# A change to a kernel

A Trainium2 kernel in raw Bass. Each change is traced through the code before it is run; then its result is given, and at the end why.

## The inputs

From the reference program:

~~~python
D_MODEL = 1024
BATCH = 1
SEQ = 2048
DEPTH = 1
CHUNK = 64
WINDOW = 128
WIN_CHUNKS = WINDOW // CHUNK
A_HEADS = 8
A_KV_HEADS = 2
A_HEAD_DIM = 64
A_GROUP = A_HEADS // A_KV_HEADS
A_WIDTH = A_HEADS * A_HEAD_DIM
A_KV_WIDTH = A_KV_HEADS * A_HEAD_DIM
B_HEADS = 4
B_KEY_DIM = 64
B_VAL_DIM = 128
B_QK_WIDTH = B_HEADS * B_KEY_DIM
B_WIDTH = B_HEADS * B_VAL_DIM
B_GATE_RANK = 16
B_GATE_NORM = 16.0
N_BRANCHES = 2
RMS_EPS = 1e-6
NEG_INF = -1e30
SPLIT_SIZES = (A_WIDTH, A_KV_WIDTH, A_KV_WIDTH, A_WIDTH,
               B_QK_WIDTH, B_QK_WIDTH, B_WIDTH, B_WIDTH,
               B_GATE_RANK, N_BRANCHES * D_MODEL)
D_IN = (A_WIDTH + 2 * A_KV_WIDTH + A_WIDTH + 2 * B_QK_WIDTH + 2 * B_WIDTH
        + B_GATE_RANK + N_BRANCHES * D_MODEL)
kernel_name = "hybrid_swa_sink_gla_adaln"
_drawn_inputs = setup_inputs
def setup_inputs(seed: int = 0) -> dict:
    key = jax.random.key(seed)
    ks = jax.random.split(key, 14)
    f32 = jnp.float32
    x = jax.random.normal(ks[0], (BATCH, SEQ, D_MODEL), f32)
    c = jax.random.normal(ks[1], (BATCH, D_MODEL), f32)
    ada_w = jax.random.normal(ks[2], (DEPTH, D_MODEL, 3 * D_MODEL), f32) * (0.5 * D_MODEL ** -0.5)
    ada_b = jax.random.normal(ks[3], (DEPTH, 3 * D_MODEL), f32) * 0.02
    norm_g = 1.0 + 0.02 * jax.random.normal(ks[4], (DEPTH, D_MODEL), f32)
    w_in = jax.random.normal(ks[5], (DEPTH, D_MODEL, D_IN), f32) * (D_MODEL ** -0.5)
    w_alpha = jax.random.normal(ks[6], (DEPTH, B_GATE_RANK, B_QK_WIDTH), f32) * (B_GATE_RANK ** -0.5)
    b_alpha = jax.random.normal(ks[7], (DEPTH, B_QK_WIDTH), f32) * 0.1
    sinks = jax.random.normal(ks[8], (DEPTH, A_HEADS), f32) * 0.5
    head_norm_g = 1.0 + 0.02 * jax.random.normal(ks[9], (DEPTH, B_VAL_DIM), f32)
    w_branch_a = jax.random.normal(ks[10], (DEPTH, A_WIDTH, D_MODEL), f32) * (A_WIDTH ** -0.5)
    w_branch_b = jax.random.normal(ks[11], (DEPTH, B_WIDTH, D_MODEL), f32) * (B_WIDTH ** -0.5)
    w_out = jax.random.normal(ks[12], (DEPTH, D_MODEL, D_MODEL), f32) * (D_MODEL ** -0.5)
    final_norm_g = 1.0 + 0.02 * jax.random.normal(ks[13], (D_MODEL,), f32)
    return {"x": x, "c": c, "ada_w": ada_w, "ada_b": ada_b, "norm_g": norm_g,
            "w_in": w_in, "w_alpha": w_alpha, "b_alpha": b_alpha, "sinks": sinks,
            "head_norm_g": head_norm_g, "w_branch_a": w_branch_a, "w_branch_b": w_branch_b,
            "w_out": w_out, "final_norm_g": final_norm_g}
def setup_inputs(seed=0):
    import zlib
    import numpy as np
    out = dict(_drawn_inputs(seed))
    spreads = {}
    factors = {'ada_b': 5.238,
     'norm_g': 8.0,
     'b_alpha': 8.0,
     'sinks': 8.0,
     'head_norm_g': 29.23,
     'final_norm_g': 7.645}
    for name, (base, spread) in spreads.items():
        noise = np.random.default_rng([zlib.crc32(name.encode()), seed]).standard_normal(out[name].shape)
        drawn = base * np.exp(spread * noise) if base else spread * noise
        out[name] = __import__('jax').numpy.asarray(drawn.astype(out[name].dtype))
    for name, factor in factors.items():
        out[name] = (out[name] * factor).astype(out[name].dtype)
    return out
~~~

## The kernel

This version passes the check below. Parts that the changes do not touch are left out, as marked.

~~~python
import numpy as np
import concourse.bass as bass
from concourse import mybir
P = 128
D = 1024
SEQ = 2048
NT = 512
TILES = SEQ // NT
KB_D = D // P
TB = NT // P
CHUNK = 64
A_HEADS, A_GROUP, A_DIM = 8, 4, 64
# ... lines 13 to 16 left out
MASKED = 1e33
SINK_SCALE = 8.0
RSQRT_MAGIC = 0x5F3759DF
QA, KA, VA, GA, QB, KB, VB, GB, ZA, ZM = 0, 512, 640, 768, 1280, 1536, 1792, 2304, 2816, 2832
PANELS = [
    ("w_in", [(QA, 512)]),
    ("w_in", [(KA, 256), (QB, 256)]),
    ("w_in", [(GA, 512)]),
    ("w_in", [(KB, 256), (ZA, RANK)]),
    ("w_in", [(VB, 512)]),
# ... lines 27 to 36 left out
P_QA, P_KVQ, P_GA, P_KZ, P_VB, P_GB = range(6)
P_ZM = (6, 7, 9, 10)
P_BR = (8, 11)
P_OUT = (12, 13)
SLOTS = 4 * len(PANELS)
DUOS = 4 * len(PANELS)
RING = 7
# ... lines 44 to 49 stand in the diff
          final_g, ada_b_row, ident_in, suffix_in, chunks_in, dist_in, out):
    F32, F32R, I32 = mybir.dt.float32, mybir.dt.float32r, mybir.dt.int32
    ACT, ALU, AX = mybir.ActivationFunctionType, mybir.AluOpType, mybir.AxisListType
    KIB = 1024
    cursor = [(nc.sbuf_base + 63) // 64 * 64]
    def place(name, shape, dt=F32, at=None):
        size = 4 * int(np.prod(shape[1:]))
        offset = cursor[0] if at is None else at
        if at is None:
            cursor[0] += (size + 31) // 32 * 32
        return nc.alloc_sbuf_tensor_at(name, shape, dt, offset=offset)
    def region(kib):
        at = cursor[0]
        cursor[0] += kib * KIB
        return at
    r_h, r_y, r_qv, r_hi, r_lo = region(32), region(32), region(16), region(16), region(16)
    h_hi = place("h_hi", [P, KB_D, NT], F32R, at=r_h)
    h_lo = place("h_lo", [P, KB_D, NT], F32R, at=r_h + 16 * KIB)
# ... lines 68 to 71 left out
    res = place("res", [P, TB, D], at=r_y)
    squares = place("squares", [P, D], at=r_y + 16 * KIB)
# ... lines 74 to 77 left out
    xn = place("xn", [P, TB, D], at=r_qv)
# ... lines 79 to 81 left out
    qbT = place("qbT", [P, 2, NT], at=r_lo)
    kb = place("kb", [P, TB, 256], at=r_lo + 4 * KIB)
    la = place("la", [P, TB, 256], at=r_lo + 8 * KIB)
    lscr = place("lscr", [P, TB, 256], at=r_lo + 12 * KIB)
    m_lo = place("m_lo", [P, KB_D, NT], F32R, at=r_lo)
    ada_ss = [place(f"ada_ss{k}", [P, 2 * D], at=(r_h if k < 4 else r_y) + 8 * KIB * (k % 4)) for k in range(KB_D)]
    ada_gt = [place(f"ada_gt{k}", [P, D], at=r_hi + 4 * KIB * k) for k in range(KB_D)]
    w_split = place("w_split_hi", [P, RING, 2, 512], F32R)
    w_split_lo = place("w_split_lo", [P, RING, 2, 512], F32R)
    stage = [place(f"stage{i}", [P, 2, 512]) for i in range(STAGES)]
    kT = place("kT", [P, CHUNK + NT])
# ... lines 93 to 95 left out
    ident = place("ident", [P, P])
    suffix = place("suffix", [P, P])
    chunks = place("chunks", [P, 2])
    gate_row = place("gate_row", [P, D])
    final_row = place("final_row", [P, D])
# ... lines 101 to 110 stand in the diff
        a = used[0]
        used[0] += n
# ... lines 113 to 119 stand in the diff
    rs_x, rs_o, rs_f = cell(4), cell(16), cell(4)
    rs_m, rs_t = cell(16), cell(16)
# ... lines 122 to 124 left out
    acc = [psum(f"acc{i}", [P, 512]) for i in range(2)]
    ps_s = psum("ps_s", [P, 4, 256])
# ... lines 127 to 137 stand in the diff
        m_plain m_hi_ready m_ready res_ready res_squared result_ready
# ... lines 139 to 150 stand in the diff
     m_plain, m_hi_ready, m_ready, res_ready, res_squared, result_ready,
     dve_step, act_step, pool_step, pe_turn, pool_turn) = (S[n] for n in names)
    CONSTS = 12
    def may_fill(t, f):
        return t * (FILLS // 2) + (f // 2 + 1)
    def filled(t, f):
        return t * FILLS + (f + 1)
    def w_src(panel, duo):
        matrix = PANELS[panel][0]
        if matrix == "w_br":
            return (w_br_a if duo < 2 else w_br_b), 2 * P * (duo % 2)
        return (w_in if matrix == "w_in" else w_out), 2 * P * duo
# ... lines 163 to 196 stand in the diff
                    pool.wait_ge(stage_loaded[s], t * (16 * loads_tile[s]) + 16 * loads_upto[d])
                    pool.wait_ge(w_used, t * DUOS + (d + 1))
                    pool.sem_inc(pool_turn, 1)
                    if d // 4 == P_QA:
                        def split_as(z, k):
                            return z[:, r, k, :].rearrange("p (j g e) -> p j g e", g=2, j=4)
                        parts = [(split_as(w_split, k), split_as(w_split_lo, k),
                                  stage[s][:, k, :].rearrange("p (g j e) -> p j g e", g=2, j=4)) for k in range(2)]
                    else:
                        parts = [(w_split[:, r, :, :n], w_split_lo[:, r, :, :n], stage[s][:, :, :n])]
# ... lines 207 to 209 left out
                    pool.wait_ge(pool_step, t * DUOS + (d + 1))
                    for hi, lo, raw in parts:
                        last = nc.gpsimd.tensor_tensor(lo, raw, hi.bitcast(F32), ALU.subtract)
                    last.then_inc(w_ready, 1)
# ... lines 214 to 246 stand in the diff
                    mm(o, a_hi, b_lo, start=False, stop=False)
                    return first, mm(o, a_lo, b_hi, start=False, stop=stop)
                def weights(panel, k, cols):
                    r = (4 * panel + k // 2) % RING
                    return w_split[:, r, k % 2, cols], w_split_lo[:, r, k % 2, cols]
                def fill(f, panel, ks, first, last_fill, step, ready=None):
                    pe.wait_ge(acc_free[f % 2], may_fill(t, f))
# ... lines 254 to 260 stand in the diff
                        if first and k == 0:
                            product.then_inc(w_used, 1)
# ... lines 263 to 266 left out
                    last.then_inc(acc_full, 1)
                def transposed(panel, f, c0, b, ks, first, last_fill, ready=None):
                    b_hi, b_lo = b
                    def step(k, start, stop):
                        w_hi, w_lo = weights(panel, k, slice(c0, c0 + P))
                        return three(acc[f % 2][:], w_hi, w_lo, b_hi[:, k, :], b_lo[:, k, :], start, stop)
                    fill(f, panel, ks, first, last_fill, step, ready)
                def by_token(panel, f, i, n, a, first, last_fill, ready=None):
                    a_hi, a_lo = a
                    tok = slice(i * P, (i + 1) * P)
                    def step(k, start, stop):
                        w_hi, w_lo = weights(panel, k, slice(0, n))
                        return three(acc[f % 2][:, :n], a_hi[:, k, tok], a_lo[:, k, tok], w_hi, w_lo, start, stop)
                    fill(f, panel, ks_all, first, last_fill, step, ready)
                def evacuated(f):
                    pe.wait_ge(acc_free[f % 2], may_fill(t, f) + 1)
                ks_all = list(range(KB_D))
                h = (h_hi, h_lo)
                def dense(s):
                    panel, b = s // 4, s % 4
                    f = first_fill(s)
                    first, last_fill = b == 0, b == 3
# ... lines 289 to 305 stand in the diff
                        transposed(panel, f, b * P, h, ks_all, first, last_fill)
                    elif panel in P_BR:
# ... lines 308 to 313 left out
                    else:
                        by_token(panel, f, b, 512, (m_hi, m_lo), first, last_fill,
                                 ready=(m_ready, lambda k: k + 1, True) if panel == P_OUT[0] and first else None)
# ... lines 317 to 322 stand in the diff
                    else:
                        pe.wait_ge(scores_read, t * 8 + u)
                    rows = slice(g * A_DIM, (g + 1) * A_DIM)
                    for j in range(A_GROUP):
# ... lines 327 to 334 stand in the diff
                    for half, c0 in ((0, P), (1, 0)):
                        for j in range(A_GROUP):
                            last = nc.tensor.transpose(ps_t[:, half, j * P:(j + 1) * P],
                                                       probs[:, u % 2, j, c0:c0 + P], ident[:])
                    last.then_inc(ptrans_full, 1)
# ... lines 340 to 346 stand in the diff
                    pe.wait_ge(ptrans_dve, t * 8 + (u + 1))
                    vc = slice(g * A_DIM, (g + 1) * A_DIM)
# ... lines 349 to 353 left out
                def y_transpose(n):
# ... lines 355 to 360 left out
                    src = ya if n < 4 else yb
# ... lines 362 to 402 left out
                def read_state(i):
# ... lines 404 to 409 left out
                    pe.sem_inc(pe_turn, 1)
                    for c2 in range(2):
                        tok = slice(i * P + c2 * CHUNK, i * P + (c2 + 1) * CHUNK)
# ... lines 413 to 416 left out
                                      qbT[rows, hp, tok], state[rows, (2 * i + c2) % 4, hp * P:(hp + 1) * P],
                                      start=True, stop=True)
# ... lines 419 to 430 stand in the diff
                        decay_logits()
                    if s == 19:
# ... lines 433 to 435 left out
                        key_values(s - 20)
                    if 21 <= s < 25:
# ... lines 438 to 451 stand in the diff
                if t is None:
                    dve.wait_ge(dve_step, steps[0])
                else:
                    dve.wait_ge(dve_step, t * DVE_TILE + (DVE_BEFORE + steps[0]))
# ... lines 456 to 485 stand in the diff
            V.memset(zaT[:], 1.0)
# ... lines 487 to 512 stand in the diff
            with dve.Fori(0, TILES) as t:
                def freed(f):
                    dve.wait_ge(acc_free[f % 2], may_fill(t, f) + 1)
                def gate(f, b, out_):
                    dve.wait_ge(gate_tanh, t * 8 + (b + 1))
                    V.scalar_tensor_tensor(out_, tmp[:, b % 2, :], 1.0, acc[f % 2][:], ALU.add, ALU.mult
                                           ).then_inc(acc_free[f % 2], 1)
                def bias_and_max(u):
                    pair, g, b = u // 2, u % 2, u % 2
                    dve.wait_ge(scores_full, t * 8 + (u + 1))
                    for j in range(A_GROUP):
                        slope = 2.0 ** -(A_GROUP * g + j + 1)
                        last = V.scalar_tensor_tensor(probs[:, b, j, CHUNK:256], dist[:, 1 if pair else 0, :],
                                                      -SINK_SCALE * slope, ps_s[:, j, 0:WIN], ALU.mult, ALU.add)
                    last.then_inc(scores_read, 1)
                    dve.wait_ge(scores_read, t * 8 + (u + 1))
                    link(V.tensor_reduce(out=maxs[:, u, :], in_=probs[:, b, :, CHUNK:256], op=ALU.max, axis=AX.X), t)
                    link(V.tensor_tensor(maxs[:, u, :], maxs[:, u, :], sink8[:, 4 * g:4 * g + 4], ALU.max), t)
                    V.tensor_tensor(esink[:, u, :], sink8[:, 4 * g:4 * g + 4], maxs[:, u, :], ALU.subtract)
                    V.tensor_scalar(nmax[:, u, :], maxs[:, u, :], -1.0 / SINK_SCALE, None, ALU.mult).then_inc(negmax, 1)
# ... lines 533 to 539 left out
                def scale_and_gate(u):
# ... lines 541 to 544 left out
                    for j in range(A_GROUP):
                        cols = slice((A_GROUP * g + j) * A_DIM, (A_GROUP * g + j + 1) * A_DIM)
# ... lines 547 to 549 left out
                def y_low(n):
                    dve.wait_ge(yT_hi_ready, t * 8 + (n + 1))
                    V.scalar_tensor_tensor(y_lo[:, n, :], ps_t[:, n % 2, :], 0.5 if n < 4 else half_g,
                                           y_hi[:, n, :].bitcast(F32), ALU.mult, ALU.subtract).then_inc(yT_ready, 1)
                def update_state(i):
                    dve.wait_ge(kv_full, t * 4 + (i + 1))
                    for c2 in range(2):
                        ch = 2 * i + c2
                        for hp in range(2):
                            cols = slice(hp * P, (hp + 1) * P)
# ... lines 560 to 562 left out
                                                          ALU.mult, ALU.add)
                        if c2 == 0:
# ... lines 565 to 570 stand in the diff
                        freed(first_fill(4 * P_ZM[2 * q + 1] + 2))
                        freed(first_fill(4 * P_ZM[2 * q + 1] + 3))
                    if n >= 2:
                        dve.wait_ge(m_ready, t * 8 + (n - 1))
                    dve.wait_ge(acc_full, filled(t, f))
                    V.scalar_tensor_tensor(tmp[:, j % 2, :], gate_a[:, j, :], 1.0, acc[f % 2][:], ALU.add, ALU.mult
                                           ).then_inc(acc_free[f % 2], 1)
                    dve.wait_ge(acc_full, filled(t, f + 1))
                    V.scalar_tensor_tensor(tmp2[:, j % 2, :], gate_b[:, j, :], 1.0, acc[(f + 1) % 2][:], ALU.add, ALU.mult
                                           ).then_inc(acc_free[(f + 1) % 2], 1)
                    freed(f)
                    freed(f + 1)
                    V.tensor_tensor(tmp[:, j % 2, :], tmp[:, j % 2, :], tmp2[:, j % 2, :], ALU.add).then_inc(m_plain, 1)
                    dve.wait_ge(m_hi_ready, t * 8 + (n + 1))
                    V.tensor_tensor(m_lo[:, n, :], tmp[:, j % 2, :], m_hi[:, n, :].bitcast(F32), ALU.subtract
                                    ).then_inc(m_ready, 1)
                for s in range(SLOTS):
# ... lines 588 to 590 left out
                    if panel == P_KVQ and b < 2 or panel == P_KZ:
                        dve.wait_ge(acc_full, filled(t, f))
# ... lines 593 to 599 stand in the diff
                    if panel == P_GA:
                        gate(f, b, ya[:, b, :])
# ... lines 602 to 615 stand in the diff
                    if s == 18:
                        dve.wait_ge(log_ready, t + 1)
                        V.scalar_tensor_tensor(la[:], ps_s[:], 0.0, lscr[:], ALU.min, ALU.subtract).then_inc(la_ready, 1)
# ... lines 619 to 621 left out
                    if s == 19:
                        dve.wait_ge(decay_ready, t + 1)
                        V.tensor_tensor(kb[:], kb[:], lscr[:], ALU.mult).then_inc(kb_ready, 1)
# ... lines 625 to 642 left out
                    if 27 <= s < 31:
# ... lines 644 to 653 stand in the diff
                        dve.wait_ge(acc_full, filled(t, f))
# ... lines 655 to 669 stand in the diff
            A = nc.scalar.activation
            steps = [0]
            ACT_BEFORE, ACT_TILE = 3, 5
            def link(ins, t=None):
                ins.then_inc(act_step, 1)
                steps[0] += 1
                if t is None:
                    act.wait_ge(act_step, steps[0])
                else:
                    act.wait_ge(act_step, t * ACT_TILE + (ACT_BEFORE + steps[0]))
            act.sem_inc(stored, 16)
            for dst, src in ((modb, ada_b), (norm_col, norm_g), (half_g, head_g),
# ... lines 682 to 684 left out
                             (final_row[:], final_g.partition_broadcast(P))):
# ... lines 686 to 709 stand in the diff
                for s in range(SLOTS):
# ... lines 711 to 713 left out
                    if panel in (P_QA, P_VB, P_GA, P_GB) + P_ZM or panel == P_KVQ and b >= 2:
                        act.wait_ge(acc_full, filled(t, f))
                    if panel == P_QA:
                        A(qT[:, b, :], a[:], ACT.Copy).then_inc(acc_free[f % 2], 1)
                    if panel == P_KVQ and b >= 2:
                        A(qbT[:, b - 2, :], a[:], ACT.Copy, scale=B_K ** -0.5).then_inc(acc_free[f % 2], 1)
# ... lines 720 to 748 left out
                    if 21 <= s < 25:
# ... lines 750 to 753 left out
                        for hd in range(B_HEADS):
                            hp, low = hd // 2, hd % 2
                            last = A(tmp2[:, 0, hd * B_V:(hd + 1) * B_V],
                                     (ps_o, ps_y)[low][:, hp * B_V:(hp + 1) * B_V], ACT.Square,
                                     accum_out=ssq_o[:, i * 4 + hd:i * 4 + hd + 1])
# ... lines 759 to 764 left out
                    if panel in P_BR:
# ... lines 766 to 776 stand in the diff
                        else:
                            act.wait_ge(res_squared, t * 4 + i)
                        act.wait_ge(res_ready, t * 8 + (5 + i))
                        A(squares[:], res[:, i, :], ACT.Square, accum_out=ssq_f[:, i:i + 1]).then_inc(res_squared, 1)
                assert steps[0] == ACT_TILE, steps
                for i in range(TB):
                    act.wait_ge(result_ready, t * 4 + (i + 1))
                    act.dma_start(out[bass.ds(t * NT + i * P, P), :], res[:, i, :]).then_inc(stored, 16)
def shape_constants():
    r = np.arange(P)
    ident = np.eye(P, dtype=np.float32)
# ... lines 788 to 794 left out
    first = np.where(seen & (key[None, :] >= CHUNK), d, np.float32(MASKED))
# ... lines 796 to 807 left out
    ident, suffix, chunks, dist = shape_constants()
# ... lines 809 to 826 left out
~~~

## The check

Each version is built for the chip and then run in the instruction-level simulator with its race detector on. The run must end, and the outputs must be finite and agree with the reference within bounds. A version can fail by a data race, a semaphore race, a deadlock, NaN or inf, wrong values, a read of memory that it has not written, or a refusal by the build. The simulator fills memory that was never written with NaN and refuses most reads of bytes that still belong to an earlier tile.

## Change 1, to the kernel above

~~~diff
--- before.py
+++ after.py
@@ -44,6 +44,7 @@
 STAGES = 2
 WIDTH = [sum(n for _, n in cols) for _, cols in PANELS]
 FILLS = SLOTS + 8
+MOD_GROUPS = [(0, D), (D, D + 512), (D + 512, 2 * D)]
 def first_fill(slot):
     return slot + sum(min(max(slot - 4 * p, 0), 4) for p in P_BR)
 def build(nc, x, c, ada_w, ada_b, norm_g, w_in, w_alpha, b_alpha, sinks, head_g, w_br_a, w_br_b, w_out,
@@ -101,10 +102,11 @@
     w_al = place("w_al", [RANK + 1, 256])
     zaT = place("zaT", [RANK + 1, NT])
     za = place("za", [P, TB, RANK])
-    cb = place("cb", [P, KB_D, P], at=cursor[0])
+    ones = place("ones", [P, P], at=r_y)
     tmp = place("tmp", [P, 2, 512])
     tmp2 = place("tmp2", [P, 2, 512])
     small = place("small", [P, 336])
+    h_plain = [tmp2[:, 0, :], tmp2[:, 1, :], tmp[:, 0, :], tmp[:, 1, :]]
     assert cursor[0] <= nc.sbuf_usable_end, cursor[0]
     used = [0]
     def cell(n):
@@ -113,7 +115,7 @@
         return small[:, a:a + n]
     c_col, c_tanh, c_silu = cell(8), cell(8), cell(8)
     shift, gscale, modb, norm_col = cell(8), cell(8), cell(16), cell(8)
-    half_g, sink8 = cell(1), cell(8)
+    half_g, sink8, ones_col = cell(1), cell(8), cell(1)
     maxs, nmax, esink, sums, rden = (cell(32).rearrange("p (u j) -> p u j", j=4) for _ in range(5))
     decay = cell(16)
     ssq_x, ssq_o, ssq_f = cell(4), cell(16), cell(4)
@@ -127,11 +129,13 @@
     ps_t = psum("ps_t", [P, 2, 512])
     ps_y = psum("ps_y", [P, 512])
     ps_o = psum("ps_o", [P, 512])
-    names = """consts_loaded c_loaded ss_loaded gt_loaded x_loaded res_loaded stored
+    first_banks = [ps_t[:, 0, :], ps_t[:, 1, :], ps_s[:, 0:2, :].rearrange("p a n -> p (a n)"),
+                   ps_s[:, 2:4, :].rearrange("p a n -> p (a n)"), ps_y[:], ps_o[:], ps_t[:, 0, :], ps_t[:, 1, :]]
+    names = """consts_loaded c_loaded stored
         w_ready w_used acc_full
-        zeroed c_tanh_done c_ready mod_full mod_ready gate_full gate_ready
-        x_squared x_scaled xT_full xT_plain h_hi_ready h_ready
-        gate_tanh
+        c_tanh_done ss_summed gt_summed mod_full gscale_ready gate_full gate_ready
+        x_squared x_scaled xT_full h_hi_ready h_ready
+        gate_tanh vT_full v_ready
         scores_full scores_read negmax probs_ready ptrans_full ptrans_act ptrans_dve pv_full y_scaled
         zaT_full zaT_ready z_full log_ready la_ready cum_full decay_ready kb_ready kv_full state_ready
         o_full o_squared o_gated yb_ready yT_full yT_hi_ready yT_ready
@@ -139,12 +143,17 @@
         dve_step act_step pool_step pe_turn pool_turn""".split()
     S = {n: nc.alloc_semaphore(n) for n in names}
     acc_free = [nc.alloc_semaphore(f"acc_free{i}") for i in range(2)]
+    xT_read = [nc.alloc_semaphore(f"xT_read{i}") for i in range(2)]
+    x_loaded = [nc.alloc_semaphore(f"x_loaded{i}") for i in range(TB)]
+    res_loaded = [nc.alloc_semaphore(f"res_loaded{i}") for i in range(TB)]
+    ss_loaded = [nc.alloc_semaphore(f"ss_loaded{k}") for k in range(KB_D)]
+    gt_loaded = [nc.alloc_semaphore(f"gt_loaded{k}") for k in range(KB_D)]
     stage_loaded = [nc.alloc_semaphore(f"stage_loaded{i}") for i in range(STAGES)]
-    (consts_loaded, c_loaded, ss_loaded, gt_loaded, x_loaded, res_loaded, stored,
+    (consts_loaded, c_loaded, stored,
      w_ready, w_used, acc_full,
-     zeroed, c_tanh_done, c_ready, mod_full, mod_ready, gate_full, gate_ready,
-     x_squared, x_scaled, xT_full, xT_plain, h_hi_ready, h_ready,
-     gate_tanh,
+     c_tanh_done, ss_summed, gt_summed, mod_full, gscale_ready, gate_full, gate_ready,
+     x_squared, x_scaled, xT_full, h_hi_ready, h_ready,
+     gate_tanh, vT_full, v_ready,
      scores_full, scores_read, negmax, probs_ready, ptrans_full, ptrans_act, ptrans_dve, pv_full, y_scaled,
      zaT_full, zaT_ready, z_full, log_ready, la_ready, cum_full, decay_ready, kb_ready, kv_full, state_ready,
      o_full, o_squared, o_gated, yb_ready, yT_full, yT_hi_ready, yT_ready,
@@ -163,34 +172,39 @@
     loads_of = [len(PANELS[d // 4][1]) for d in range(DUOS)]
     loads_upto = [sum(n for e, n in enumerate(loads_of[:d + 1]) if e % STAGES == d % STAGES) for d in range(DUOS)]
     loads_tile = [sum(n for e, n in enumerate(loads_of) if e % STAGES == i) for i in range(STAGES)]
-    def x_tile(t):
-        return x[bass.ds(t * NT, NT), :].rearrange("(i p) d -> p i d", p=P)
+    def x_block(t, i):
+        return x[bass.ds(t * NT + i * P, P), :]
     block = nc.Block()
     with block:
         @block.sync
         def _(sp):
             sp.dma_start(c_col, c).then_inc(c_loaded, 16)
-            for k in range(KB_D):
-                sp.dma_start(ada_ss[k][:], ada_w[k * P:(k + 1) * P, 0:2 * D]).then_inc(ss_loaded, 16)
-            sp.dma_start(xn[:], x[0:NT, :].rearrange("(i p) d -> p i d", p=P)).then_inc(x_loaded, 16)
+            for i in range(TB):
+                sp.dma_start(xn[:, i, :], x[i * P:(i + 1) * P, :]).then_inc(x_loaded[i], 16)
+            def load_duo(d):
+                src, row = w_src(d // 4, d % 4)
+                col = 0
+                for first, n in PANELS[d // 4][1]:
+                    sp.dma_start(stage[d % STAGES][:, :, col:col + n],
+                                 src[row:row + 2 * P, first:first + n].rearrange("(k p) n -> p k n", p=P)
+                                 ).then_inc(stage_loaded[d % STAGES], 16)
+                    col += n
+            for d in range(STAGES):
+                load_duo(d)
+            for m0, m1 in MOD_GROUPS:
+                for k in range(KB_D):
+                    sp.dma_start(ada_ss[k][:, m0:m1], ada_w[k * P:(k + 1) * P, m0:m1]).then_inc(ss_loaded[k], 16)
             with sp.Fori(0, TILES) as t:
-                for d in range(DUOS):
-                    sp.wait_ge(w_ready, t * DUOS + (d + 1))
-                    src, row = w_src(d // 4, d % 4)
-                    col = 0
-                    for first, n in PANELS[d // 4][1]:
-                        sp.dma_start(stage[d % STAGES][:, :, col:col + n],
-                                     src[row:row + 2 * P, first:first + n].rearrange("(k p) n -> p k n", p=P)
-                                     ).then_inc(stage_loaded[d % STAGES], 16)
-                        col += n
-                sp.wait_ge(m_ready, t * KB_D + KB_D)
-                sp.dma_start(xn[:], x_tile((t + 1) % TILES)).then_inc(x_loaded, 16)
-                sp.dma_start(res[:], x_tile(t)).then_inc(res_loaded, 16)
-            sp.wait_ge(x_loaded, 16 * (TILES + 1))
+                for d in range(STAGES, DUOS + STAGES):
+                    sp.wait_ge(w_ready, t * DUOS + (d - STAGES + 1))
+                    load_duo(d % DUOS)
+            for xl in x_loaded:
+                sp.wait_ge(xl, 16 * (TILES + 1))
+            for i in range(STAGES):
+                sp.wait_ge(stage_loaded[i], TILES * (16 * loads_tile[i]) + 16 * loads_upto[i])
             sp.wait_ge(stored, 16 + 16 * TB * TILES)
         @block.gpsimd
         def _(pool):
-            pool.sem_inc(w_ready, STAGES)
             with pool.Fori(0, TILES) as t:
                 for d in range(DUOS):
                     n, r, s = WIDTH[d // 4], d % RING, d % STAGES
@@ -214,33 +228,24 @@
         @block.tensor
         def _(pe):
             mm = nc.tensor.matmul
-            def x_transpose(T, k):
-                if k == 0:
-                    pe.wait_ge(x_scaled, T + 1)
-                if k >= 2:
-                    pe.wait_ge(xT_plain, T * KB_D + (k - 1))
+            def x_transpose(bank, T, k):
                 for i in range(TB):
-                    last = nc.tensor.transpose(ps_t[:, k % 2, i * P:(i + 1) * P], xn[:, i, k * P:(k + 1) * P], ident[:])
+                    last = nc.tensor.transpose(bank[:, i * P:(i + 1) * P], xn[:, i, k * P:(k + 1) * P], ident[:])
                 last.then_inc(xT_full, 1)
             pe.sem_inc(w_used, RING - 1)
-            pe.wait_ge(c_ready, 1)
-            pe.wait_ge(ss_loaded, 16 * KB_D)
-            for j in range(16):
-                for k in range(KB_D):
-                    last = mm(acc[0][:, j:j + 1], ada_ss[k][:, j * P:(j + 1) * P], c_silu[:, k:k + 1],
-                              start=(k == 0), stop=(k == KB_D - 1))
-            last.then_inc(mod_full, 1)
             pe.wait_ge(consts_loaded, 16 * CONSTS)
-            for k in range(KB_D):
-                x_transpose(0, k)
-            pe.wait_ge(gt_loaded, 16 * KB_D)
-            for half in range(2):
-                if half:
-                    pe.wait_ge(gate_ready, 1)
-                for k in range(KB_D):
-                    last = mm(acc[1][:], cb[:, k, :], ada_gt[k][:, half * 512:half * 512 + 512],
-                              start=(k == 0), stop=(k == KB_D - 1))
-                last.then_inc(gate_full, 1)
+            pe.wait_ge(x_scaled, 1)
+            for k in range(6):
+                x_transpose(first_banks[k], 0, k)
+            for n, (m0, m1) in enumerate(MOD_GROUPS):
+                pe.wait_ge(ss_summed, n + 1)
+                for j in range(m0 // P, m1 // P):
+                    last = mm(acc[n // 2][:, j:j + 1], ada_ss[0][:, j * P:(j + 1) * P], ones_col,
+                              start=True, stop=True)
+                last.then_inc(mod_full, 1)
+            for k in (6, 7):
+                pe.wait_ge(xT_read[k % 2], 1)
+                x_transpose(first_banks[k], 0, k)
             with pe.Fori(0, TILES) as t:
                 def three(o, a_hi, a_lo, b_hi, b_lo, start, stop):
                     first = mm(o, a_hi, b_hi, start=start, stop=False)
@@ -254,7 +259,7 @@
                     for k in ks:
                         duo = 4 * panel + k // 2
                         if first and k % 2 == 0:
-                            pe.wait_ge(w_ready, t * DUOS + (duo + 1 + STAGES))
+                            pe.wait_ge(w_ready, t * DUOS + (duo + 1))
                         if ready is not None and k == ks[0] or ready is not None and ready[2]:
                             pe.wait_ge(ready[0], t * 8 + ready[1](k))
                         product, last = step(k, k == ks[0], k == ks[-1])
@@ -289,17 +294,8 @@
                     if panel == P_QA:
                         transposed(panel, f, b * P, h, ks_all, first, last_fill,
                                    ready=(h_ready, lambda k: k + 1, True) if first else None)
-                    elif panel == P_KVQ and b == 1:
-                        pe.wait_ge(acc_free[f % 2], may_fill(t, f))
-                        for i in range(TB):
-                            tok = slice(i * P, (i + 1) * P)
-                            for k in ks_all:
-                                w_hi, w_lo = weights(panel, k, slice(P, 2 * P))
-                                _, last = three(acc[f % 2][:, tok], h_hi[:, k, tok], h_lo[:, k, tok], w_hi, w_lo,
-                                             k == 0, k == KB_D - 1)
-                        last.then_inc(acc_full, 1)
                     elif panel == P_KVQ:
-                        transposed(panel, f, (0, 0, 256, 384)[b], h, ks_all, first, last_fill)
+                        transposed(panel, f, b * P, h, ks_all, first, last_fill)
                     elif panel in (P_GA, P_KZ, P_VB, P_GB):
                         by_token(panel, f, b, WIDTH[panel], h, first, last_fill)
                     elif panel in P_ZM:
@@ -317,6 +313,7 @@
                 def scores(u):
                     pair, g = u // 2, u % 2
                     if u == 0:
+                        pe.wait_ge(gate_ready, 1)
                         evacuated(2)
                         evacuated(3)
                         evacuated(first_fill(4 * P_KVQ))
@@ -327,8 +324,21 @@
                         last = mm(ps_s[:, j, 0:WIN], qT[rows, j, pair * P:(pair + 1) * P],
                                   kT[rows, pair * P:pair * P + WIN], start=True, stop=True)
                     last.then_inc(scores_full, 1)
+                def adaln_gate():
+                    pe.wait_ge(gt_summed, 1)
+                    for half in range(2):
+                        last = mm(ps_s[:, 2 * half:2 * half + 2, :], ones[:], ada_gt[0][:, half * 512:half * 512 + 512],
+                                  start=True, stop=True)
+                    last.then_inc(gate_full, 1)
+                def v_transpose():
+                    evacuated(first_fill(4 * P_KVQ + 1))
+                    for i in range(TB):
+                        last = nc.tensor.transpose(ps_t[:, 0, i * P:(i + 1) * P], tmp2[:, 0, i * P:(i + 1) * P], ident[:])
+                    last.then_inc(vT_full, 1)
                 def transpose_probs(u):
                     pe.wait_ge(probs_ready, t * 8 + (u + 1))
+                    if u == 0:
+                        pe.wait_ge(v_ready, t + 1)
                     if u:
                         pe.wait_ge(ptrans_act, t * 8 + u)
                         pe.wait_ge(ptrans_dve, t * 8 + u)
@@ -340,7 +350,7 @@
                 def attend(u):
                     pair, g = u // 2, u % 2
                     if u == 0:
-                        evacuated(first_fill(4 * P_KVQ + 1))
+                        pe.wait_ge(v_ready, t + 1)
                     else:
                         pe.wait_ge(y_scaled, t * 8 + u)
                     pe.wait_ge(ptrans_act, t * 8 + (u + 1))
@@ -419,12 +429,17 @@
                     last.then_inc(o_full, 1)
                 for s in range(SLOTS):
                     dense(s)
+                    if 0 <= s - 7 < 8:
+                        scores(s - 7)
                     if 0 <= s - 9 < 8:
                         attend(s - 9)
                     if 0 <= s - 8 < 8:
                         transpose_probs(s - 8)
-                    if 0 <= s - 7 < 8:
-                        scores(s - 7)
+                    if s == 4:
+                        with pe.If(t == 0):
+                            adaln_gate()
+                    if s == 6:
+                        v_transpose()
                     if s == 16:
                         za_transpose()
                     if s == 17:
@@ -438,14 +453,18 @@
                         read_state(s - 21)
                     if 27 <= s < 31:
                         y_transpose(s - 23)
-                    if 52 <= s:
-                        x_transpose(t + 1, 2 * (s - 52))
-                        x_transpose(t + 1, 2 * (s - 52) + 1)
+                    if 51 <= s < 55:
+                        for k in (2 * (s - 51), 2 * (s - 51) + 1):
+                            if k == 0:
+                                pe.wait_ge(x_scaled, (t + 1) + 1)
+                            if k >= 2:
+                                pe.wait_ge(xT_read[k % 2], (t + 1) * 4 + k // 2)
+                            x_transpose(ps_t[:, k % 2, :], t + 1, k)
         @block.vector
         def _(dve):
             V = nc.vector
             steps = [0]
-            DVE_BEFORE, DVE_TILE = 22, 82
+            DVE_BEFORE, DVE_TILE = 46, 86
             def link(ins, t=None):
                 ins.then_inc(dve_step, 1)
                 steps[0] += 1
@@ -456,30 +475,28 @@
             def rsqrt(out_, sq, n, count, t):
                 m, a = rs_m[:, :count], rs_t[:, :count]
                 link(V.tensor_scalar(m, sq, 1.0 / n, EPS, ALU.mult, ALU.add), t)
-                link(V.tensor_scalar(a.bitcast(I32), m.bitcast(I32), 1, None, ALU.logical_shift_right), t)
-                link(V.tensor_scalar(out_.bitcast(I32), a.bitcast(I32), -1.0, float(RSQRT_MAGIC), ALU.mult, ALU.add), t)
+                V.tensor_scalar(out_.bitcast(I32), m.bitcast(I32), -0.5, float(RSQRT_MAGIC), ALU.mult, ALU.add)
+                link(V.tensor_scalar(a, m, -0.5, None, ALU.mult), t)
                 for _ in range(3):
-                    link(V.tensor_tensor(a, out_, out_, ALU.mult), t)
-                    link(V.tensor_tensor(a, a, m, ALU.mult), t)
-                    link(V.tensor_scalar(a, a, -0.5, 1.5, ALU.mult, ALU.add), t)
-                    link(V.tensor_tensor(out_, out_, a, ALU.mult), t)
+                    if count == 1:
+                        link(V.scalar_tensor_tensor(m, out_, a, out_, ALU.mult, ALU.mult), t)
+                    else:
+                        link(V.tensor_tensor(m, out_, out_, ALU.mult), t)
+                        link(V.tensor_tensor(m, m, a, ALU.mult), t)
+                    link(V.scalar_tensor_tensor(out_, m, 1.5, out_, ALU.add, ALU.mult), t)
             def x_scale(T, t):
                 dve.wait_ge(x_squared, T + 1)
                 rsqrt(rs_x, ssq_x, D, TB, t)
                 for i in range(TB):
                     last = V.tensor_scalar(xn[:, i, :], xn[:, i, :], rs_x[:, i:i + 1], None, ALU.mult)
                 last.then_inc(x_scaled, 1)
-            def modulate(T, k):
-                for kk in (k, k + 1):
-                    if kk >= 2:
-                        dve.wait_ge(h_ready, T * KB_D + (kk - 1))
-                    dve.wait_ge(xT_full, T * KB_D + (kk + 1))
-                    V.tensor_scalar(tmp2[:, kk % 2, :], ps_t[:, kk % 2, :], gscale[:, kk:kk + 1], shift[:, kk:kk + 1],
-                                    ALU.mult, ALU.add).then_inc(xT_plain, 1)
-                for kk in (k, k + 1):
-                    dve.wait_ge(h_hi_ready, T * KB_D + (kk + 1))
-                    V.tensor_tensor(h_lo[:, kk, :], tmp2[:, kk % 2, :], h_hi[:, kk, :].bitcast(F32),
-                                    ALU.subtract).then_inc(h_ready, 1)
+            def affine(T, k, bank, buf):
+                dve.wait_ge(xT_full, T * KB_D + (k + 1))
+                V.tensor_scalar(buf, bank, gscale[:, k:k + 1], shift[:, k:k + 1], ALU.mult, ALU.add
+                                ).then_inc(xT_read[0], 1)
+            def h_low(T, k, buf):
+                dve.wait_ge(h_hi_ready, T * KB_D + (k + 1))
+                V.tensor_tensor(h_lo[:, k, :], buf, h_hi[:, k, :].bitcast(F32), ALU.subtract).then_inc(h_ready, 1)
             V.memset(kT[:, 0:CHUNK], 0.0)
             V.memset(v[:, 0, :], 0.0)
             V.memset(state[:, 3, :], 0.0)
@@ -487,26 +504,55 @@
             dve.wait_ge(c_tanh_done, 1)
             link(V.scalar_tensor_tensor(c_silu, c_tanh, 1.0, c_col, ALU.add, ALU.mult))
             link(V.tensor_scalar(c_silu, c_silu, 0.5, None, ALU.mult))
-            for k in range(KB_D):
-                last = V.tensor_copy(cb[:, k, :], c_silu[:, k:k + 1].to_broadcast([P, P]))
-            last.then_inc(c_ready, 1)
+            V.memset(ones_col, 1.0)
+            x_scale(0, None)
+            def weigh(parts, cols, loaded, count):
+                for k in range(KB_D):
+                    dve.wait_ge(loaded[k], count)
+                    part, total = parts[k][:, cols], parts[0][:, cols]
+                    if k == 0:
+                        link(V.tensor_scalar(total, part, c_silu[:, 0:1], None, ALU.mult))
+                    elif k < KB_D - 1:
+                        link(V.scalar_tensor_tensor(total, part, c_silu[:, k:k + 1], total, ALU.mult, ALU.add))
+                    else:
+                        last = V.scalar_tensor_tensor(total, part, c_silu[:, k:k + 1], total, ALU.mult, ALU.add)
+                return last
+            for n, (m0, m1) in enumerate(MOD_GROUPS):
+                weigh(ada_ss, slice(m0, m1), ss_loaded, 16 * (n + 1)).then_inc(ss_summed, 1)
+            def finish_scale(n, k0):
+                four = slice(k0, k0 + 4)
+                link(V.tensor_tensor(gscale[:, four], acc[n][:, 8 + k0:12 + k0], modb[:, 8 + k0:12 + k0], ALU.add))
+                V.scalar_tensor_tensor(gscale[:, four], gscale[:, four], 1.0, norm_col[:, four], ALU.add, ALU.mult
+                                       ).then_inc(gscale_ready, 1)
+                dve.wait_ge(gscale_ready, n + 1)
+                dve.sem_inc(acc_free[n], 1)
             dve.wait_ge(consts_loaded, 16 * CONSTS)
+            dve.wait_ge(mod_full, 2)
+            V.tensor_tensor(shift, acc[0][:, 0:8], modb[:, 0:8], ALU.add)
+            finish_scale(0, 0)
+            affine(0, 0, first_banks[0], h_plain[0])
+            affine(0, 2, first_banks[2], h_plain[2])
+            h_low(0, 0, h_plain[0])
+            h_low(0, 1, h_plain[1])
+            dve.wait_ge(mod_full, 3)
+            finish_scale(1, 4)
+            dve.wait_ge(h_ready, 1)
+            affine(0, 4, first_banks[4], h_plain[0])
+            h_low(0, 2, h_plain[2])
+            h_low(0, 3, h_plain[3])
+            dve.wait_ge(h_ready, 3)
+            affine(0, 6, first_banks[6], h_plain[2])
+            for k in range(4, KB_D):
+                h_low(0, k, h_plain[k % 4])
             link(V.tensor_scalar(sink8, sink8, SINK_SCALE, None, ALU.mult))
             link(V.tensor_scalar(half_g, half_g, 0.5, None, ALU.mult))
-            x_scale(0, None)
-            dve.wait_ge(mod_full, 1)
-            V.tensor_tensor(shift, acc[0][:, 0:8], modb[:, 0:8], ALU.add)
-            link(V.tensor_tensor(gscale, acc[0][:, 8:16], modb[:, 8:16], ALU.add))
-            link(V.scalar_tensor_tensor(gscale, gscale, 1.0, norm_col, ALU.add, ALU.mult))
-            dve.sem_inc(acc_free[0], 1)
-            for k in range(0, KB_D, 2):
-                modulate(0, k)
-            for half in range(2):
-                cols = slice(half * 512, half * 512 + 512)
-                dve.wait_ge(gate_full, half + 1)
-                V.tensor_tensor(gate_row[:, cols], gate_row[:, cols], acc[1][:], ALU.add).then_inc(gate_ready, 1)
-            dve.wait_ge(gate_ready, 2)
-            dve.sem_inc(acc_free[1], 1)
+            dve.wait_ge(ss_summed, 3)
+            V.memset(ones[:], 1.0)
+            weigh(ada_gt, slice(0, D), gt_loaded, 16).then_inc(gt_summed, 1)
+            dve.wait_ge(gate_full, 1)
+            V.tensor_tensor(gate_row[:], gate_row[:], ps_s[:].rearrange("p a n -> p (a n)"), ALU.add
+                            ).then_inc(gate_ready, 1)
+            dve.wait_ge(gate_ready, 1)
             link(V.tensor_scalar(gate_row[:], gate_row[:], 0.5, None, ALU.mult))
             assert steps[0] == DVE_BEFORE, steps
             steps[0] = 0
@@ -565,6 +611,13 @@
                             link(last, t)
                     last.then_inc(state_ready, 1)
                     dve.wait_ge(state_ready, t * 4 + (i + 1))
+                def normalise(blocks):
+                    i0, n = blocks[0], len(blocks)
+                    dve.wait_ge(res_squared, t * 4 + (i0 + n))
+                    rsqrt(rs_f[:, i0:i0 + n], ssq_f[:, i0:i0 + n], D, n, t)
+                    for i in blocks:
+                        V.scalar_tensor_tensor(res[:, i, :], res[:, i, :], rs_f[:, i:i + 1], final_row[:],
+                                               ALU.mult, ALU.mult).then_inc(result_ready, 1)
                 def merge(s, q, j):
                     f, n = first_fill(s), 4 * q + j
                     if j == 0:
@@ -593,7 +646,8 @@
                     if panel == P_KVQ and b == 0:
                         V.tensor_copy(kT[:, CHUNK:], a[:]).then_inc(acc_free[f % 2], 1)
                     if panel == P_KVQ and b == 1:
-                        V.tensor_copy(v[:, 1:, :].rearrange("p i c -> p (i c)"), a[:]).then_inc(acc_free[f % 2], 1)
+                        dve.wait_ge(h_ready, t * 8 + 8)
+                        V.tensor_copy(tmp2[:, 0, :], a[:]).then_inc(acc_free[f % 2], 1)
                     if panel == P_KZ:
                         V.tensor_copy(kb[:, b, :], a[:, 0:256])
                         V.tensor_copy(za[:, b, :], a[:, 256:256 + RANK]).then_inc(acc_free[f % 2], 1)
@@ -602,14 +656,16 @@
                     if panel == P_GB:
                         gate(f, 4 + b, yb[:, b, :])
                     if s == 6:
+                        dve.wait_ge(vT_full, t + 1)
+                        V.tensor_copy(v[:, 1:, :].rearrange("p i c -> p (i c)"), ps_t[:, 0, :]).then_inc(v_ready, 1)
                         dve.wait_ge(stored, t * (16 * TB) + 16)
                         V.memset(probs[:, :, :, 0:CHUNK], 0.0)
+                    if 0 <= s - 7 < 8:
+                        bias_and_max(s - 7)
                     if 0 <= s - 9 < 8:
                         scale_and_gate(s - 9)
                     if 0 <= s - 8 < 8:
                         denominators(s - 8)
-                    if 0 <= s - 7 < 8:
-                        bias_and_max(s - 7)
                     if s == 16:
                         dve.wait_ge(zaT_full, t + 1)
                         V.tensor_copy(zaT[0:RANK, :], ps_t[0:RANK, 0, :]).then_inc(zaT_ready, 1)
@@ -644,10 +700,12 @@
                         y_low(s - 23)
                     if panel in P_BR:
                         merge(s, P_BR.index(panel), b)
+                    if s == 55:
+                        normalise((2,))
                     if panel in P_OUT:
                         cols = slice(P_OUT.index(panel) * 512, P_OUT.index(panel) * 512 + 512)
-                        if s == 4 * P_OUT[0]:
-                            dve.wait_ge(res_loaded, t * 16 + 16)
+                        if panel == P_OUT[0]:
+                            dve.wait_ge(res_loaded[b], t * 16 + 16)
                         n = 4 * P_OUT.index(panel) + b
                         if n >= 2:
                             dve.wait_ge(res_ready, t * 8 + (n - 1))
@@ -655,15 +713,19 @@
                         V.tensor_tensor(tmp[:, b % 2, :], a[:], gate_row[:, cols], ALU.mult).then_inc(acc_free[f % 2], 1)
                         freed(f)
                         V.tensor_tensor(res[:, b, cols], res[:, b, cols], tmp[:, b % 2, :], ALU.add).then_inc(res_ready, 1)
-                    if s == 51:
+                    if s == 50:
                         x_scale(t + 1, t)
-                    if s >= 52:
-                        modulate(t + 1, 2 * (s - 52))
-                dve.wait_ge(res_squared, t * 4 + 4)
-                rsqrt(rs_f, ssq_f, D, TB, t)
-                for i in range(TB):
-                    V.scalar_tensor_tensor(res[:, i, :], res[:, i, :], rs_f[:, i:i + 1], final_row[:], ALU.mult, ALU.mult
-                                           ).then_inc(result_ready, 1)
+                    if 51 <= s < 55:
+                        k = 2 * (s - 51)
+                        if k:
+                            dve.wait_ge(h_ready, (t + 1) * KB_D + (k - 1))
+                        affine(t + 1, k, ps_t[:, 0, :], h_plain[0])
+                        h_low(t + 1, k, h_plain[0])
+                        h_low(t + 1, k + 1, h_plain[1])
+                    if s == 54:
+                        normalise((0, 1))
+                    if s == 55:
+                        normalise((3,))
                 assert steps[0] == DVE_TILE, steps
         @block.scalar
         def _(act):
@@ -686,24 +748,34 @@
                 act.dma_start(dst, src).then_inc(consts_loaded, 16)
             act.dma_start(w_al[0:RANK, :], w_alpha).then_inc(consts_loaded, 16)
             act.dma_start(w_al[RANK:RANK + 1, :], b_alpha).then_inc(consts_loaded, 16)
-            for k in range(KB_D):
-                act.dma_start(ada_gt[k][:], ada_w[k * P:(k + 1) * P, 2 * D:3 * D]).then_inc(gt_loaded, 16)
             act.wait_ge(c_loaded, 16)
             A(c_tanh, c_col, ACT.Tanh, scale=0.5).then_inc(c_tanh_done, 1)
-            def x_square(T, t):
-                act.wait_ge(x_loaded, 16 * T + 16)
-                for i in range(TB):
-                    square = A(squares[:], xn[:, i, :], ACT.Square, accum_out=ssq_x[:, i:i + 1])
-                    if i < TB - 1:
+            def x_square(T, t, blocks=(0, 1, 2, 3)):
+                junk = squares[:] if t is not None else tmp2[:].rearrange("p a n -> p (a n)")
+                for i in blocks:
+                    act.wait_ge(x_loaded[i], 16 * T + 16)
+                    square = A(junk, xn[:, i, :], ACT.Square, accum_out=ssq_x[:, i:i + 1])
+                    if i == 3:
+                        square.then_inc(x_squared, 1)
+                    else:
                         link(square, t)
-                square.then_inc(x_squared, 1)
-            def h_high(T, k):
-                act.wait_ge(xT_plain, T * KB_D + (k + 1))
-                A(h_hi[:, k, :], tmp2[:, k % 2, :], ACT.Copy).then_inc(h_hi_ready, 1)
-            act.wait_ge(mod_full, 1)
+            def affine(T, k, bank, buf):
+                act.wait_ge(xT_full, T * KB_D + (k + 1))
+                A(buf, bank, ACT.Identity, bias=shift[:, k:k + 1], scale=gscale[:, k:k + 1]).then_inc(xT_read[1], 1)
+            def h_high(T, k, buf):
+                act.wait_ge(xT_read[k % 2], T * 4 + (k // 2 + 1))
+                A(h_hi[:, k, :], buf, ACT.Copy).then_inc(h_hi_ready, 1)
             x_square(0, None)
+            act.wait_ge(ss_loaded[KB_D - 3], 16 * len(MOD_GROUPS))
             for k in range(KB_D):
-                h_high(0, k)
+                act.dma_start(ada_gt[k][:], ada_w[k * P:(k + 1) * P, 2 * D:3 * D]).then_inc(gt_loaded[k], 16)
+            for k in range(0, KB_D, 2):
+                act.wait_ge(gscale_ready, 1 + (k + 1) // 4)
+                if k >= 4:
+                    act.wait_ge(h_ready, k - 2)
+                affine(0, k + 1, first_banks[k + 1], h_plain[(k + 1) % 4])
+                h_high(0, k, h_plain[k % 4])
+                h_high(0, k + 1, h_plain[(k + 1) % 4])
             assert steps[0] == ACT_BEFORE, steps
             steps[0] = 0
             with act.Fori(0, TILES) as t:
@@ -766,11 +838,29 @@
                         n = 4 * P_BR.index(panel) + b
                         act.wait_ge(m_plain, t * 8 + (n + 1))
                         A(m_hi[:, n, :], tmp[:, b % 2, :], ACT.Copy).then_inc(m_hi_ready, 1)
-                    if s == 50:
-                        x_square(t + 1, t)
+                    if s == 4 * P_BR[1] + 2:
+                        act.wait_ge(m_ready, t * 8 + 6)
+                        for i in (0, 2):
+                            act.dma_start(xn[:, i, :], x_block((t + 1) % TILES, i)).then_inc(x_loaded[i], 16)
+                    if s == 4 * P_BR[1] + 3:
+                        act.wait_ge(m_ready, t * 8 + 8)
+                        act.dma_start(res[:, 0, :], x_block(t, 0)).then_inc(res_loaded[0], 16)
+                        for i in (1, 3):
+                            act.dma_start(xn[:, i, :], x_block((t + 1) % TILES, i)).then_inc(x_loaded[i], 16)
+                        for i in (1, 2, 3):
+                            act.dma_start(res[:, i, :], x_block(t, i)).then_inc(res_loaded[i], 16)
+                    if s == 48:
+                        x_square(t + 1, t, (0, 2))
+                    if s == 49:
+                        x_square(t + 1, t, (1, 3))
+                    if 51 <= s < 55:
+                        k = 2 * (s - 51)
+                        if k:
+                            act.wait_ge(h_ready, (t + 1) * KB_D + k)
+                        affine(t + 1, k + 1, ps_t[:, 1, :], h_plain[1])
+                        h_high(t + 1, k, h_plain[0])
+                        h_high(t + 1, k + 1, h_plain[1])
                     if s >= 52:
-                        h_high(t + 1, 2 * (s - 52))
-                        h_high(t + 1, 2 * (s - 52) + 1)
                         i = s - 52
                         if i == 0:
                             act.wait_ge(x_squared, t + 2)
~~~

### Trace

1. The hunks, in order.
- `MOD_GROUPS` splits the 2048 ada columns into 0:1024, 1024:1536 and 1536:2048.
- `cb` goes, and `ones` sits at `r_y`. `h_plain` aliases the tmp2 and tmp halves, and `ones_col` is a new cell.
- `first_banks` names the ps_t, ps_s, ps_y and ps_o banks.
- Semaphores: `x_loaded`, `res_loaded`, `ss_loaded`, `gt_loaded` and `xT_read` become lists. `ss_summed`, `gt_summed`, `gscale_ready`, `vT_full` and `v_ready` are new.
- SP: x by block, two stage loads, then 24 ada loads. The loop loads two duos ahead. The x and res reloads move to ACT.
- PE: six early transposes, modulation by a ones column, `adaln_gate` in tile 0, `v_transpose`, and scores before attend. Next-tile transposes start at s=51.
- DVE: shorter `rsqrt`, `weigh`, split `finish_scale`, and affine work shared with ACT. `normalise` runs in pieces.
- ACT: late ada_gt loads, odd affines, and squares at s=48 and 49.

2. Does the step count still assert? Preamble links are c_silu 2, `rsqrt` 2+9=11, three weighs 3*7=21, two finish_scale 2, sink8 and half_g 2, gt weigh 7 and gate_row 1. That is 46, equal to `DVE_BEFORE`. Per tile, old rsqrt has 15 links. Three calls fit 82 with 37 other links. New: x 11, o 11, then 11+8+8 for normalise, giving 49+37=86. The constant agrees.

3. Is the new rsqrt right? `m*(-0.5)+MAGIC` on int bits is the usual seed with fp32 rounding. Then a=-0.5m, m=out*out*a, and out=(m+1.5)*out. That is Newton's step. The unlinked seed is followed by a linked op before its first read, so its value is available.

4. Weight ring. SP preloads duos 0 and 1. For d=2 it waits w_ready>=1, meaning duo 0 has been split by Pool and stage 0 is free. For d=57 it waits t*56+56 and loads duo 1 of the next tile. PE waits duo+1. The final wait covers TILES full rounds plus one prefetch per stage. The counts close.

5. PE/DVE cycle over the gate? DVE stops before its loop on `gate_full`. PE reaches `adaln_gate` after dense(0..4). Fills 0..3 are freed by ACT with `qT`, and fill 4 needs only fill 2. `gt_summed` needs no PE work of the loop. DVE then continues, and scores(0) waits `gate_ready` before overwriting ps_s. No cycle appears here.

6. Bank reuse: k=6 and k=7 overwrite ps_t banks 0 and 1 after `xT_read[0]>=1` and `xT_read[1]>=1`, the reads of k=0 and k=1. In the loop, k=2 waits (t+1)*4+1, which matches four affines per engine per tile. The v path writes tmp2 after `h_ready` reaches t*8+8. PE transposes after acc_free, DVE copies under `vT_full`, and probs transposes wait `v_ready`. These hold.

7. ada loads and their waits, run by hand. SP executes
`for m0, m1 in MOD_GROUPS: for k ...: dma_start(ada_ss[k][:, m0:m1], ...).then_inc(ss_loaded[k], 16)`
with no wait between any of the 24. For k=0 the DMAs are group 0 (columns 0:1024), group 1 (1024:1536) and group 2 (1536:2048), all adding 16 to `ss_loaded[0]`. DVE waits `loaded[k]` for `16 * (n + 1)`: 16, 32, 48.
At n=0, can 16 be reached without all of group 0? The Trainium skill's DMA page says a DMA's 16 increments come from engines that finish independently. Two in-flight DMAs sharing a semaphore can satisfy a wait before the first has landed. It also says that one issuing queue does not order completions. Group 1 for k=0 is issued eight DMAs later, but nothing holds it until group 0 completes or until DVE has waited. Engine 15 can lag on group 0 while another engine supplies its second increment, so 16 is met by mixed increments. The same holds for 32, with groups 1 and 2. Only 48 is the full total.
ACT's wait on `ss_loaded[KB_D - 3]` for 48 is sound but orders nothing for the earlier waits. `x_loaded[i]`, `res_loaded[i]` and `gt_loaded[k]` each have one DMA in flight when waited on, unlike this list. No printed line closes the suspicion: the waits for 16 and 32 are ambiguous.

8. Who still reads the ada bytes when h_hi is written? `ada_ss[0]` lies at r_h, 8192 bytes. `h_hi` lies at r_h too, 2048 bytes per k. h_hi[:,3,:] is bytes 6144:8192, which is `ada_ss[0][:, 1536:2048]`, group 2, read by PE for j=12..15 after `ss_summed` 3.
ACT at k=2 waits `gscale_ready, 1 + 3 // 4` = 1, and `finish_scale(0, 0)` follows only mod_full>=2. `h_high(0, 3)` then waits its own xT_read[1]>=2. `h_high(0, 2)` just before it needs DVE's `affine(0, 2)`, which also precedes `dve.wait_ge(mod_full, 3)`. So ACT's write of h_hi k=3 has no edge after PE's group 2 reads. That is a second fault, a write-after-read data race, though PE's four short matmuls would usually be done. Slices k=0..2 are covered by mod_full 2, and k=4..7 lie in ada_ss[1], read only by DVE earlier.

9. Other aliases: `ones` overwrites ada_ss[4] after DVE's own weighing and the ss_summed wait. The preamble junk in tmp2 precedes x_squared, and DVE writes h_plain after that. ada_gt reaches into r_lo, where qbT is written at s=6, after PE passed gt_summed at s=4. The homes of the buffers in lines 68-81 are partly left out, and the verdict does not use them.

10. Tail: normalise((0,1)) at s=54 needs res_squared t*4+2, from ACT at s=52 and 53. The piece for block 2 at s=55 needs t*4+3, from s=54. Block 3 follows res_ready 8. Nothing hangs in the printed lines.

11. Weighing. Two orderings are missing. The first reached is DVE's opening wait on `ss_loaded[0]` for 16, which later groups' increments can meet. The h_hi k=3 overwrite comes afterwards. The forecast is a semaphore race, with the data race as the nearest alternative should the detector treat one queue's DMAs as ordered.

Verdict before the run: it fails with a semaphore race (chance of passing: 14 in 100).

### Result

The version failed with a semaphore race.

~~~text
SemaphoreRace: DVE (I-3143) waits for semaphore $170 ss_loaded0 >= 16, which can be met by SP (I-116) (incremented it to 16) and also by SP (I-132) (incremented it to 48): on hardware the wait may pass after either.
~~~

## Trying a fix

Step 7 found it: DVE I-3143's `ss_loaded0 >= 16` ($170) can follow SP I-116 (to 16) or SP I-132 (to 48). Each group and `k` needs its own semaphore. Step 8's overwrite also needs mending: ACT must wait for `mod_full` 3 before writing `h_hi` slice 3.

~~~diff
--- before.py
+++ after.py
@@ -147,5 +147,5 @@
     x_loaded = [nc.alloc_semaphore(f"x_loaded{i}") for i in range(TB)]
     res_loaded = [nc.alloc_semaphore(f"res_loaded{i}") for i in range(TB)]
-    ss_loaded = [nc.alloc_semaphore(f"ss_loaded{k}") for k in range(KB_D)]
+    ss_loaded = [[nc.alloc_semaphore(f"ss_loaded{n}_{k}") for k in range(KB_D)] for n in range(len(MOD_GROUPS))]
     gt_loaded = [nc.alloc_semaphore(f"gt_loaded{k}") for k in range(KB_D)]
     stage_loaded = [nc.alloc_semaphore(f"stage_loaded{i}") for i in range(STAGES)]
@@ -192,7 +192,7 @@
             for d in range(STAGES):
                 load_duo(d)
-            for m0, m1 in MOD_GROUPS:
+            for n, (m0, m1) in enumerate(MOD_GROUPS):
                 for k in range(KB_D):
-                    sp.dma_start(ada_ss[k][:, m0:m1], ada_w[k * P:(k + 1) * P, m0:m1]).then_inc(ss_loaded[k], 16)
+                    sp.dma_start(ada_ss[k][:, m0:m1], ada_w[k * P:(k + 1) * P, m0:m1]).then_inc(ss_loaded[n][k], 16)
             with sp.Fori(0, TILES) as t:
                 for d in range(STAGES, DUOS + STAGES):
@@ -519,5 +519,5 @@
                 return last
             for n, (m0, m1) in enumerate(MOD_GROUPS):
-                weigh(ada_ss, slice(m0, m1), ss_loaded, 16 * (n + 1)).then_inc(ss_summed, 1)
+                weigh(ada_ss, slice(m0, m1), ss_loaded[n], 16).then_inc(ss_summed, 1)
             def finish_scale(n, k0):
                 four = slice(k0, k0 + 4)
@@ -767,9 +767,11 @@
                 A(h_hi[:, k, :], buf, ACT.Copy).then_inc(h_hi_ready, 1)
             x_square(0, None)
-            act.wait_ge(ss_loaded[KB_D - 3], 16 * len(MOD_GROUPS))
+            act.wait_ge(ss_loaded[-1][KB_D - 3], 16)
             for k in range(KB_D):
                 act.dma_start(ada_gt[k][:], ada_w[k * P:(k + 1) * P, 2 * D:3 * D]).then_inc(gt_loaded[k], 16)
             for k in range(0, KB_D, 2):
                 act.wait_ge(gscale_ready, 1 + (k + 1) // 4)
+                if k == 2:
+                    act.wait_ge(mod_full, 3)
                 if k >= 4:
                     act.wait_ge(h_ready, k - 2)
~~~

Each of the 24 ada loads then has its own semaphore, so a wait for 16 has one possible source. The added ACT wait puts PE's group 2 reads before the slice 3 write; PE needs only `ss_summed` 3, which DVE gives before any wait on ACT's second pair, so no cycle forms. Sixteen more semaphores should fit in the 256 on the core, of which some are reserved. The main risk is a fault hidden by the first, perhaps in left-out lines around the reordered scores. Chance of passing: 77 in 100.

The patched version passed the check.

The run confirms that the patched version passes; it was not run on a chip. Separate semaphores cure the ambiguous wait and keep the 24 loads in flight. "Each group and `k` needs its own semaphore" is too strict: one semaphore per group, waited on for its full `16 * KB_D`, would also be unambiguous. No run tested ACT's `mod_full` wait alone; it also holds slice 2, giving up its overlap with PE's group 2 reads. "PE needs only `ss_summed` 3" is false: PE also waits `pe.wait_ge(x_scaled, 1)` and `consts_loaded`, neither needing ACT's second pair.

## Why change 1 failed

The Trainium skill's DMA page says that, with two DMAs in flight on one semaphore, a wait for the first one's count can pass before its data has landed, because early engine completions of the second fill the count. An increment that a wait did not count is safe if ordered after the wait or after the counted increments; here it is neither. Before the change each `ada_ss[k]` was one DMA, and PE waited for the whole `16 * KB_D`. A chip would be exposed too: that page reports stale partitions on trn2.

The trace in hindsight. Step 7 decided it: no wait between the 24 loads, three DMAs per `ss_loaded[k]`, and waits of which only the one for 48 is unambiguous.

The sums 46 and 86 in step 2, the wait of t*56+56 at d=57 in step 4, and h_hi slice 3 at bytes 6144:8192 in step 8 all recount.

Step 8's second fault was not shown by the message. The patched version orders that write, and the race itself was never reported. Step 9 left aliases open on lines left out. Step 1 is wrong that `xT_read` becomes a list: it is new in the change, and `xT_plain` goes.

To carry over. When one load is split into several DMAs issued together, check whether they share a semaphore: a wait for any count below the total of all in flight does not prove that the first piece has landed.
